# A change to a kernel

A Trainium2 kernel in raw Bass. Each change is traced through the code before it is run; then its result is given, and at the end why.

## The inputs

From the reference program:

~~~python
D_MODEL = 1024
BATCH = 1
SEQ = 512
DEPTH = 1
CHUNK = 64
D_RNN = 1024
RNN_BLOCKS = 16
RNN_BLOCK_DIM = D_RNN // RNN_BLOCKS
CONV_WIDTH = 4
LRU_C = 8.0
N_HEADS = 16
N_KV_HEADS = 4
HEAD_DIM = 64
D_ATTN = N_HEADS * HEAD_DIM
D_KV = N_KV_HEADS * HEAD_DIM
IDX_HEADS = 8
IDX_DIM = 64
TOPK_MAX = 256
D_FF = 4 * D_MODEL
N_BRANCHES = 2
EPS = 1e-6
SPLITS = (D_RNN, D_RNN, D_ATTN, D_KV, D_KV, IDX_HEADS * IDX_DIM, IDX_DIM, IDX_HEADS, N_BRANCHES * D_MODEL)
D_IN = D_RNN + D_RNN + D_ATTN + D_KV + D_KV + IDX_HEADS * IDX_DIM + IDX_DIM + IDX_HEADS + N_BRANCHES * D_MODEL
MEM_LEN = 256
GLA_HEADS = 4
GLA_DK = 64
GLA_DV = 128
GLA_RANK = 16
GLA_TAU = 16.0
GLA_CHUNK = 64
SWA_HEADS = 8
SWA_KV_HEADS = 2
SWA_DH = 64
WINDOW = 128
REL_BUCKETS = 32
REL_MAX_DIST = 128
CROSS_HEADS = 4
CROSS_DH = D_MODEL // CROSS_HEADS
D_FF_2 = 2816
CONV_WIDTH_2 = 3
GLA_KW = GLA_HEADS * GLA_DK
GLA_VW = GLA_HEADS * GLA_DV
SWA_QW = SWA_HEADS * SWA_DH
SWA_KVW = SWA_KV_HEADS * SWA_DH
def setup_inputs(seed=0):
    out = dict(first_inputs(seed))
    for name, value in second_inputs(seed + 1).items():
        if name != "x":
            out[name + "_2"] = value
    return out
def setup_inputs(seed=0):
    import zlib
    import numpy as np
    out = dict(_drawn_inputs(seed))
    spreads = {}
    factors = {'norm1_w': 3.591,
     'rg_ba': 8.0,
     'rg_bx': 8.0,
     'q_norm_w': 8.0,
     'k_norm_w': 8.0,
     'idx_k_norm_w': 6.307,
     'gate_b': 8.0,
     'norm2_w': 2.814,
     'norm_mix_2': 4.761,
     'b_alpha_2': 3.636,
     'gla_gain_2': 8.0,
     'sinks_2': 45.048,
     'norm_cross_2': 8.0,
     'norm_mem_2': 8.0,
     'norm_ffn_2': 15.76,
     'conv_b_2': 32.405,
     'norm_final_2': 8.076}
    for name, (base, spread) in spreads.items():
        noise = np.random.default_rng([zlib.crc32(name.encode()), seed]).standard_normal(out[name].shape)
        drawn = base * np.exp(spread * noise) if base else spread * noise
        out[name] = __import__('jax').numpy.asarray(drawn.astype(out[name].dtype))
    for name, factor in factors.items():
        out[name] = (out[name] * factor).astype(out[name].dtype)
    return out
~~~

## The kernel

This version passes the check below. Parts that the changes do not touch are left out, as marked.

~~~python
from contextlib import ExitStack
import numpy as np
import concourse.bass as bass
from concourse import mybir
F32 = mybir.dt.float32
F32R = mybir.dt.float32r
BF16 = mybir.dt.bfloat16
I32 = mybir.dt.int32
ALU = mybir.AluOpType
ACT = mybir.ActivationFunctionType
AX = mybir.AxisListType.X
ds = bass.ds
P = 128
T = 512
D = 1024
KT = D // P
QT = T // P
MEM = 256
EPS = 1e-6
SLOTS = 4
PIECES = 4
# ... lines 22 to 33 left out
J_OUT2 = 156
# ... lines 35 to 63 left out
    def did(self, ins):
        ins.then_inc(self.sem, 1)
        self.n += 1
# ... lines 67 to 76 left out
def build(nc, w_all, x_t, mem_t, vecs, consts, rg_w, consts2, row_table, out):
    with ExitStack() as ctx:
        def sb(name, shape, dt=F32):
            return ctx.enter_context(nc.sbuf_tensor(name, shape, dt))
        def sem(name):
            return ctx.enter_context(nc.semaphore(name))
        raw = sb("w_raw", [P, SLOTS, KT * P])
        w_hi = sb("w_hi", [P, SLOTS, KT * P], F32R)
        w_lo = sb("w_lo", [P, SLOTS, KT * P], F32R)
        a_hi = sb("a_hi", [P, KT, T], F32R)
        a_lo = sb("a_lo", [P, KT, T], F32R)
        b_hi = sb("b_hi", [P, KT, T], F32R)
        b_lo = sb("b_lo", [P, KT, T], F32R)
        vec = sb("vec", [P, NVEC])
        cst = sb("cst", [P, 4 * P + 8])
        ident = cst[:, 0:P]
# ... lines 93 to 101 left out
        sq = sb("sq", [P, 2, T])
# ... lines 103 to 105 left out
        arena = sb("arena", [P, 38, T])
        x = arena[:, 30:38, :]
        def tiles(i, n=1):
            return arena[:, i:i + n, :]
        def flat(ap):
            return ap.rearrange("p a b -> p (a b)")
# ... lines 112 to 134 left out
        ra = [arena[:, 17, :], arena[:, 18, :]]
        rt = [arena[:, 8, :], arena[:, 19, :]]
        rgw = flat(tiles(24, 4)).rearrange("p (f c) -> p f c", c=2 * P)
        in2 = tiles(0, 19)
        in2_tile = [12] + list(range(12)) + list(range(13, 19))
        c2 = flat(tiles(27, 2))
        w_alpha = c2[:, 0:256]
        rel_rows = c2[:, 256:384]
        bucket = c2[:, 384:768]
        g_qd = tiles(19, 2)
        g_ki = tiles(23, 2)
        g_ke = tiles(25, 2).rearrange("p a b -> p (a b)").rearrange("p (t c) -> p t c", c=256)
        g_bc = tiles(27, 2)
        g_e = arena[:, 29, :]
        g_vt = [arena[:, i, :].rearrange("p (t c) -> p t c", c=P) for i in (27, 28, 29, 0)]
# ... lines 150 to 160 stand in the diff
        c_k = flat(tiles(8, 4)).rearrange("p (k c) -> p k c", c=MEM)
        c_v = flat(tiles(12, 4)).rearrange("p (e c) -> p e c", c=D)
        c_p = [flat(tiles(i, 2)).rearrange("p (n c) -> p n c", c=MEM) for i in (22, 24)]
        c_pt = [[arena[:, i, :] for i in pair] for pair in ((20, 21), (26, 27), (0, 1), (2, 3))]
        c_vt = flat(tiles(16, 4)).rearrange("p (k c) -> p k c", c=MEM)
        memx = flat(tiles(20, 4)).rearrange("p (k c) -> p k c", c=MEM)
        rstd_m = arena[:, 28, 0:MEM]
        f_u = [flat(tiles(i, 2))[:, 0:PAD + T] for i in (0, 2)]
        f_c = [arena[:, 4, :], arena[:, 5, :]]
        f_s = arena[:, 6, :]
        f_h = arena[:, 7, :]
        o_out = tiles(8, 8)
        job_ps = [ctx.enter_context(nc.psum_tensor(f"job{i}", [P, T], F32)) for i in range(2)]
        s_ps = [ctx.enter_context(nc.psum_tensor(f"score{i}", [P, T], F32)) for i in range(3)]
        t_ps = [ctx.enter_context(nc.psum_tensor(f"turn{i}", [P, T], F32)) for i in range(2)]
        o_ps = ctx.enter_context(nc.psum_tensor("o", [P, T], F32))
# ... lines 177 to 182 left out
        def bank(k):
# ... lines 184 to 186 left out
        raw_landed = [sem(f"raw_landed{i}") for i in range(SLOTS)]
        x_landed = [sem(f"x_landed{i}") for i in range(4)]
        SEMS = {}
        def s(name):
            if name not in SEMS:
                SEMS[name] = sem(name)
            return SEMS[name]
        def vcol(name, i=0, n=1):
            if isinstance(i, int):
                return vec[:, VEC[name] + i:VEC[name] + i + n]
            return vec[:, ds(i + VEC[name], n)]
# ... lines 198 to 201 left out
        def _(sp):
            for sl in range(SLOTS):
                if sl >= 1:
                    sp.wait_ge(x_landed[sl], 16)
                sp.dma_start(raw[:, sl], w_all[sl]).then_inc(raw_landed[sl], 16)
            with sp.Fori(1, J_END // SLOTS) as i:
                for sl in range(SLOTS):
                    sp.wait_ge(s("lo_ready"), i * (SLOTS * PIECES) + (sl + 1 - SLOTS) * PIECES)
                    sp.dma_start(raw[:, sl], w_all[ds(i * SLOTS + sl, 1)].rearrange("a p c -> p (a c)")).then_inc(
# ... lines 211 to 216 left out
        def _(pool):
            with pool.Fori(0, J_END // SLOTS) as i:
                for sl in range(SLOTS):
                    pool.wait_ge(s("hi_ready"), i * SLOTS + (sl + 1))
                    for piece in range(PIECES):
                        c = slice(piece * KT * P // PIECES, (piece + 1) * KT * P // PIECES)
                        nc.gpsimd.tensor_tensor(w_lo[:, sl, c], raw[:, sl, c], w_hi[:, sl, c].bitcast(F32),
                                                ALU.subtract).then_inc(s("lo_ready"), 1)
# ... lines 225 to 232 left out
        w_max = [small[:, 32 + 4 * i:36 + 4 * i] for i in range(2)]
        w_sum = [small[:, 40 + 4 * i:44 + 4 * i] for i in range(2)]
        w_snk = [small[:, 48 + 4 * i:52 + 4 * i] for i in range(2)]
        w_inv = [small[:, 56 + 4 * i:60 + 4 * i] for i in range(2)]
        neg_sinks = small[:, 64:72]
        @block.tensor
        def _(pe):
            mm, tp = nc.tensor.matmul, nc.tensor.transpose
            def block_of(k, kts, hi, lo, n=T, last=7, pieces=False):
                sl, ps = k % SLOTS, bank(k)
                for kt in kts:
                    if pieces and kt % (KT // PIECES) == 0:
                        pe.wait_ge(s("lo_ready"), k * PIECES + kt * PIECES // KT + 1)
# ... lines 246 to 252 left out
            def open_job(k, m=0):
                if not early(k, m):
                    pe.wait_ge(s("lo_ready"), m * (4 * PIECES) + (k + 1) * PIECES)
                if not (isinstance(m, int) and k + 4 * m < 5):
                    pe.wait_ge(s("job_taken"), 4 * m + (k - 1) if k > 6 else 2)
            def job(k, hi, lo, m=0, n=T, last=7, tiles_ready=None):
                open_job(k, m)
                if tiles_ready is None:
                    block_of(k, range(last + 1), hi, lo, n, last, early(k, m)).then_inc(s("job_done"), 1)
                    return
                counts, base = tiles_ready
                for kt in range(last + 1):
                    pe.wait_ge(counts, base + kt + 1)
                    ins = block_of(k, [kt], hi, lo, n, last, early(k, m))
                ins.then_inc(s("job_done"), 1)
# ... lines 268 to 274 left out
            def spread(ps, col, tokens=QT, rows=slice(0, P)):
                for t in range(tokens):
                    ins = mm(ps[rows, t * P:t * P + P],
                             rcol[:, t, col:col + 1].to_broadcast([P, rows.stop - rows.start]),
                             ident, start=True, stop=True)
# ... lines 280 to 427 left out
            with pe.Fori(1, 4) as g:
# ... lines 429 to 431 left out
                with pe.Fori(0, 2) as i:
                    for c in range(4):
                        job(J_FF + 8 + c, a_hi, a_lo, m=g * 4 + i,
                            tiles_ready=(s("flo_ready"), g * 8) if c == 0 else None)
# ... lines 436 to 443 left out
            pe.wait_ge(s("job_taken"), J_IN2 + 1)
            mm(s_ps[2][:, 0:384], rel_rows, bucket, start=True, stop=True).then_inc(s("rel_mm"), 1)
# ... lines 446 to 449 left out
            pe.wait_ge(s("job_taken"), J_IN2 + 9)
# ... lines 451 to 497 left out
            def go_spread(h):
                pe.wait_ge(s("go_inv"), h + 1)
                if h >= 2:
                    pe.wait_ge(s("go_normed"), h - 1)
                spread(job_ps[h % 2], 4 + h).then_inc(s("go_spread"), 1)
            for c2 in range(2):
                pe.wait_ge(s("at_ready"), 2 * c2 + 2)
                if c2 == 1:
# ... lines 506 to 508 left out
                    pe.wait_ge(s("go_ready"), 2)
                    pe.wait_ge(s("go_sq"), 2)
                for half in range(2):
                    h = 2 * c2 + half
                    for t in range(QT):
                        c = slice(t * P, t * P + P)
                        mm((o_ps, s_ps[1])[half][:, c], g_vt[h][:, t, :], g_at[h][:, c], start=t == 0, stop=False,
                           skip_group_check=True)
                for n in range(1, 8):
                    for half in range(2):
                        r = slice(64 * half, 64 * half + 64)
                        c = slice(64 * n, 64 * n + 64)
                        ins = mm((o_ps, s_ps[1])[half][:, c], g_st[r, c2, n, :], g_qd[r, c2, c],
                                 start=False, stop=n == 7, skip_group_check=True)
                        if n == 7:
                            ins.then_inc(s("go_mm"), 1)
            in2_jobs(18, 1)
            go_square_sum(2)
            go_square_sum(3)
            pe.wait_ge(s("job_taken"), J_OUT2)
            go_spread(0)
            go_spread(1)
            for t in range(QT):
                ins = tp(t_ps[0][:, t * P:t * P + P], in2[:, 18, t * P:t * P + P], ident)
            ins.then_inc(s("sv_turned"), 1)
            def bias_band(c):
                mm(t_ps[(c + 1) % 2][:], flip, s_toep[:, 2 * c:2 * c + 2, :], start=True, stop=True).then_inc(
# ... lines 536 to 541 stand in the diff
            for c in (2, 3):
# ... lines 543 to 593 stand in the diff
            for c in range(2, 8):
                job(J_QC + c, b_hi, b_lo)
            job(J_MEM, a_hi, a_lo, n=MEM, tiles_ready=(s("memlo_ready"), 0))
            pe.wait_ge(s("memacc_done"), 8)
            sum_stat(acc, 20, ones2, 2).then_inc(s("norm_sum"), 1)
            norm_job(5, J_MEM + 1, a_hi, a_lo, MEM, 2)
            def cross_scores(c):
                pe.wait_ge(s("job_taken"), J_MEM + 2 * c + 2)
                if c >= 2:
                    pe.wait_ge(s("cr_exp"), 4 * (c - 1))
                for q in range(QT):
                    for e in range(2):
                        ins = mm(banks[c % 2][q // 2][:, q % 2 * 256:q % 2 * 256 + 256],
# ... lines 607 to 609 left out
            def turn_values(c):
                pe.wait_ge(s("job_taken"), J_MEM + 8 + 2 * c + 2)
# ... lines 612 to 628 left out
            def cross_values(c):
                pe.wait_ge(s("cv_ready"), c + 1)
                for k in range(2):
                    if c >= 1:
                        pe.wait_ge(s("clo_ready"), 2 * c + k - 1)
                    else:
                        pe.wait_ge(s("job_taken"), J_OC - 1 + k)
# ... lines 636 to 672 left out
            k, done = J_FF2, 0
            for gi, g in enumerate(FF2_GROUPS):
# ... lines 675 to 683 left out
                k, done = k + 2 * g, done + g
                open_job(k)
                for kt in range(g - 2):
                    pe.wait_ge(s("hlo_ready"), done - g + kt + 1)
# ... lines 688 to 690 left out
                for kt in (g - 2, g - 1):
                    pe.wait_ge(s("hlo_ready"), done - g + kt + 1)
                    ins = block_of(k, [kt], a_hi, a_lo, last=g - 1)
                ins.then_inc(s("job_done"), 1)
                block_of(k + 1, range(g - 2, g), a_hi, a_lo, last=g - 1).then_inc(s("job_done"), 1)
# ... lines 696 to 708 left out
        def _(act):
            fn = nc.scalar.activation
            def split(k, m=0):
                sl = k % SLOTS
                act.wait_ge(raw_landed[sl], 16 * m + 16 * (k // SLOTS + 1))
                if not (isinstance(m, int) and k + 4 * m < SLOTS):
                    act.wait_ge(s("job_done"), 4 * m + (k - 3))
                fn(w_hi[:, sl], raw[:, sl], ACT.Copy).then_inc(s("hi_ready"), 1)
# ... lines 717 to 727 left out
            def prep(n, f, name, hi):
                square_tile(n, f, x[:, f, :])
                fn(hi[:, f, :], x[:, f, :], ACT.Copy, scale=vcol(name, f)).then_inc(s("xhi_ready"), 1)
# ... lines 731 to 764 left out
            fn(iw, t_ps[1][:].rearrange("p (t c) -> p t c", c=P)[:, :, 64:72], ACT.Copy,
               scale=float((64 ** -0.5) * (8 ** -0.5))).then_inc(s("iw_ready"), 1)
# ... lines 767 to 797 left out
            def conv_head(f):
# ... lines 799 to 802 left out
                fn(rc[u], rx[u][:, PAD:PAD + T], ACT.Identity, scale=vcol("conv_w", f + 24),
                   bias=vcol("conv_b", f)).then_inc(s("conv_head"), 1)
# ... lines 805 to 869 left out
            for p in range(8):
# ... lines 871 to 881 left out
                fn(gate, gate, ACT.Tanh, scale=0.5, bias=scol(48, p)).then_inc(s("gate_ready"), 1)
                take_turned(p)
                act.wait_ge(s("att_pv"), p + 1)
                fn(y_att[:, p, :], o_ps[:], ACT.Copy).then_inc(s("att_out"), 1)
# ... lines 886 to 888 left out
            with act.Fori(0, 2) as i:
                for c in range(4):
                    split(J_G1 + 3 + c, i)
                    fn(at(b_hi, i * 4 + c), at(y_att, i * 4 + c), ACT.Copy).then_inc(s("yhi_ready"), 1)
                    act.wait_ge(s("job_taken"), i * 4 + (J_G1 + c + 1))
                    fn(at(sg1, i * 4 + c), at(sg1, i * 4 + c), ACT.Tanh, scale=0.5,
                       bias=scol(56, i * 4 + c)).then_inc(s("sg_ready"), 1)
            with act.Fori(0, 2) as i:
                for c in range(4):
                    split(J_OA + 3 + c, i)
                    act.wait_ge(s("mix_ready"), i * 4 + (c + 1))
                    fn(at(a_hi, i * 4 + c), at(mix, i * 4 + c), ACT.Copy, scale=0.5).then_inc(s("mhi_ready"), 1)
            for f in range(8):
                split(J_OUT + 3 + f)
                act.wait_ge(s("job_taken"), J_OUT + f + 1)
                prep(1, f, "norm2", b_hi)
            def ff_hidden(c, g, i):
                n = g * 8 + i * 4 + (c + 1)
                act.wait_ge(s("job_taken"), g * 16 + i * 4 + (J_FF + c + 1))
# ... lines 908 to 933 left out
            for f in range(8):
                split(J_FF + 59 + f)
                act.wait_ge(s("job_taken"), J_FF + 57 + f)
# ... lines 937 to 944 left out
            fn(row_sb[:, 0:384], s_ps[2][:, 0:384], ACT.Copy).then_inc(s("rel_row"), 1)
# ... lines 946 to 948 left out
            for c in range(2):
                act.wait_ge(s("z_min"), c + 1)
                fn(sq[:, c, :], s_ps[c][:], ACT.Abs, bias=vcol("b_alpha", c)).then_inc(s("gla_ln"), 1)
            act.wait_ge(s("gla_ln"), 2)
            for c in range(2):
                fn(sq[:, c, :], sq[:, c, :], ACT.Exp, scale=-1.0).then_inc(s("gla_ln"), 1)
            act.wait_ge(s("gla_ln"), 4)
            for c in range(2):
                fn(sq[:, c, :], sq[:, c, :], ACT.Ln, bias=1.0).then_inc(s("gla_ln"), 1)
            split(J_IN2 + 8)
            act.wait_ge(s("row_stored"), 16)
            for c in range(2):
# ... lines 961 to 963 left out
                else:
                    act.wait_ge(s("g_end_ready"), 1)
                    fn(g_dec, g_end, ACT.Exp, scale=1 / 16).then_inc(s("gla_dec"), 1)
                fn(g_e, g_bc[:, c, :], ACT.Exp, scale=1 / 16).then_inc(s("gla_exp"), 1)
                fn(sq[:, 0, :], g_bc[:, c, :], ACT.Exp, scale=-1 / 16).then_inc(s("gla_exp"), 1)
                act.wait_ge(s("gla_left"), c + 1)
                fn(sq[:, 1, :], sq[:, 1, :], ACT.Exp, scale=1 / 16).then_inc(s("gla_exp"), 1)
# ... lines 971 to 974 left out
            for h in range(4):
                if h == 2:
                    split(J_IN2 + 14)
                act.wait_ge(s("gv_turned"), h + 1)
                fn(g_vt[h], t_ps[h % 2][:].rearrange("p (t c) -> p t c", c=P), ACT.Copy).then_inc(
                    s("gvt_ready"), 1)
            split(J_IN2 + 15)
            for c in range(2):
                act.wait_ge(s("gk_turned"), c + 1)
                fn(g_ke[:, :, c * P:c * P + P], t_ps[c][:].rearrange("p (t c) -> p t c", c=P),
                   ACT.Copy).then_inc(s("get_ready"), 1)
            for k in range(16, 20):
                split(J_IN2 + k)
                if k == 17:
                    act.wait_ge(s("job_taken"), J_IN2 + 13)
                    for h in range(4):
# ... lines 991 to 997 stand in the diff
            def go_square_root(h):
                act.wait_ge(s("go_sum"), h + 1)
                fn(rcol[:, :, 4 + h], go_sums[h][:, :, 0], ACT.Sqrt, scale=1.0 / P, bias=eps).then_inc(s("go_root"), 1)
            go_take(0)
            go_take(1)
            go_square_root(0)
            split(J_IN2 + 20)
            go_square_root(1)
            go_take(2)
            go_take(3)
            split(J_IN2 + 21)
            act.dma_start(s_toep, bass.AP(row_table.tensor, 0, [[1, P], [384, 8], [1, 256]])).then_inc(
                s("toep_landed"), 16)
            go_square_root(2)
            go_square_root(3)
            def bias_copy(c):
                act.wait_ge(s("bias_mm"), c + 1)
                fn(s_bias[:, 2 * c:2 * c + 2, :], t_ps[(c + 1) % 2][:].rearrange("p (h c) -> p h c", c=256),
# ... lines 1016 to 1060 stand in the diff
            norm_root(4)
            split(J_QC + 4)
            take_rstd(4)
            act.wait_ge(s("mem_landed"), 16)
            act.wait_ge(s("acc_done"), 32)
            for f in range(8):
                if f < 6:
                    split(J_QC + 5 + f)
                if f >= 2:
                    act.wait_ge(s("memacc_done"), f - 1)
                fn(sq[:, f % 2, 0:MEM], memx[:, f, :], ACT.Square).then_inc(s("memsq"), 1)
                fn(a_hi[:, f, 0:MEM], memx[:, f, :], ACT.Copy, scale=vcol("mem", f)).then_inc(s("memhi"), 1)
            split(J_MEM + 3)
# ... lines 1074 to 1079 left out
            def cross_exp(c):
                act.wait_ge(s("cr_max"), c + 1)
                for q in range(QT):
                    fn(c_p[c % 2][:, q, :], bank2[c % 2][q // 2][:, q % 2 * 256:q % 2 * 256 + 256], ACT.Exp,
                       bias=w_max[c % 2][:, q:q + 1], scale=1 / 16,
# ... lines 1085 to 1090 left out
            def take_turned(c):
                for e in range(2):
                    act.wait_ge(s("cr_turn"), 2 * c + e + 1)
                    fn(c_pt[c][e], t_ps[e][:], ACT.Copy).then_inc(s("cr_pt"), 1)
            def take_values(c):
                act.wait_ge(s("cv_turned"), c + 1)
                fn(c_v[:, :, 2 * c * P:(2 * c + 2) * P], t_ps[0][:].rearrange("p (e c) -> p e c", c=2 * P),
                   ACT.Copy).then_inc(s("cv_ready"), 1)
            def high_values(c):
                for k in range(2):
                    act.wait_ge(s("cr_pv"), 2 * c + k + 1)
                    fn(a_hi[:, 2 * c + k, :], job_ps[k][:], ACT.Copy).then_inc(s("chi_ready"), 1)
# ... lines 1103 to 1133 left out
            for f in range(8):
                split(J_OC + 3 + f)
                act.wait_ge(s("job_taken"), J_OC + f + 1)
                prep(4, f, "ffn", b_hi)
            def ff2_pair(p, job0, i, f, m):
                for u in range(2):
                    act.wait_ge(s("job_taken"), i * 4 + (job0 + u + 1))
                    col = i * 2 + (22 * u + p)
                    fn(f_c[u], f_u[u][:, PAD:PAD + T], ACT.Identity, scale=vcol("conv_w2", col + 88),
                       bias=vcol("conv_b2", col)).then_inc(s("f_head"), 1)
# ... lines 1144 to 1146 left out
                fn(at(a_hi, i * 2 + f), f_h, ACT.Copy).then_inc(s("hhi_ready"), 1)
            k, done = J_FF2, 0
            for gi, g in enumerate(FF2_GROUPS):
# ... lines 1150 to 1163 left out
                k, done = k + 2 * g, done + g
# ... lines 1165 to 1181 left out
        def _(dve):
            v = nc.vector
            st = Steps(dve, s("dve_step"))
            did, settle = st.did, st.wait
            def stt(out_, a, sc, b, op0=ALU.mult, op1=ALU.mult):
                return v.scalar_tensor_tensor(out=out_, in0=a, scalar=sc, in1=b, op0=op0, op1=op1)
            def tt(out_, a, b, op):
                return v.tensor_tensor(out_, a, b, op)
            def ts(out_, a, s1, s2=None, op0=ALU.mult, op1=ALU.bypass):
                if s2 is None:
                    return v.tensor_scalar(out_, a, s1, None, op0)
                return v.tensor_scalar(out_, a, s1, s2, op0, op1)
            def done(k, m=0):
                dve.wait_ge(s("job_done"), 4 * m + (k + 1))
# ... lines 1196 to 1209 left out
            def prep(n, f, name, hi, lo):
                add_square(n, f)
                lo_part(n, f, name, hi, lo)
# ... lines 1213 to 1423 left out
            def add_to_x(k, f):
                done(k)
                tt(x[:, f, :], x[:, f, :], job_ps[k % 2][:], ALU.add).then_inc(s("job_taken"), 1)
                dve.wait_ge(s("job_taken"), k + 1)
# ... lines 1428 to 1431 left out
            def ff_hidden(c, g, i):
# ... lines 1433 to 1437 left out
                stt(act_t[:, c % 2, :], job_ps[k % 2][:], 0.0, rstd[:], ALU.max, ALU.mult).then_inc(
# ... lines 1439 to 1442 left out
            def ff_down(c, g, i):
                done(J_FF + 8 + c, g * 4 + i)
                xf = at(x, i * 4 + c)
                tt(xf, xf, job_ps[(J_FF + c) % 2][:], ALU.add).then_inc(s("job_taken"), 1)
# ... lines 1447 to 1466 left out
            def take_in2(first, n=1):
                for k in range(first, first + n):
                    take(J_IN2 + k, in2[:, in2_tile[k], :])
# ... lines 1470 to 1472 left out
            for c in range(2):
                ts(g_bc[:, c, :], s_ps[c][:], vcol("b_alpha", c), 0.0, ALU.add, ALU.min).then_inc(
# ... lines 1475 to 1496 left out
            for c in range(2):
# ... lines 1498 to 1500 left out
                tt(sq[:, 1, :].rearrange("p (n c) -> p n c", c=64),
                   g_end[:, c, :].unsqueeze(2).to_broadcast([P, 8, 64]), bc8, ALU.subtract).then_inc(
# ... lines 1503 to 1505 left out
                tt(g_ki[:, c, :], in2[:, 2 + c, :], sq[:, 0, :], ALU.mult).then_inc(s("g_ki_ready"), 1)
# ... lines 1507 to 1509 left out
                tt(in2[:, 2 + c, :], in2[:, 2 + c, :], sq[:, 1, :], ALU.mult).then_inc(s("gk_end"), 1)
# ... lines 1511 to 1515 left out
            for h in range(4):
# ... lines 1517 to 1519 left out
                v.copy_predicated(g_at[h].rearrange("p (t c) -> p t c", c=P),
                                  in_chunk.bitcast(I32).unsqueeze(1).to_broadcast([P, QT, P]),
                                  (s_ps + s_ps)[h][:].rearrange("p (t c) -> p t c", c=P)).then_inc(
                    s("at_ready"), 1)
            dve.wait_ge(s("gla_dec"), 1)
            for n in range(7):
                dve.wait_ge(s("state_mm"), n // 2 + 1)
                if n >= 1:
                    dve.wait_ge(s("state_taken"), n)
                    settle()
                if n in (2, 4, 6):
                    take_in2(12 + n // 2)
                for h in range(4):
                    r = slice(64 * (h % 2), 64 * (h % 2) + 64)
                    new, add = g_st[r, h // 2, n + 1, :], t_ps[n % 2][r, h * P:h * P + P]
                    if n == 0:
                        ins = v.tensor_copy(new, add)
                    else:
                        ins = stt(new, g_st[r, h // 2, n, :], g_dec[r, h // 2, n:n + 1], add, ALU.mult, ALU.add)
# ... lines 1539 to 1613 stand in the diff
                dve.wait_ge(s("memsq"), f + 1)
                if f == 0:
                    v.tensor_copy(acc[:, 0:MEM], sq[:, 0, 0:MEM]).then_inc(s("memacc_done"), 1)
                else:
                    dve.wait_ge(s("memacc_done"), f)
                    tt(acc[:, 0:MEM], acc[:, 0:MEM], sq[:, f % 2, 0:MEM], ALU.add).then_inc(s("memacc_done"), 1)
                dve.wait_ge(s("memhi"), f + 1)
                stt(a_lo[:, f, 0:MEM], memx[:, f, :], vcol("mem", f), a_hi[:, f, 0:MEM].bitcast(F32), ALU.mult,
                    ALU.subtract).then_inc(s("memlo_ready"), 1)
            norm_inverse(5, 2)
            def cross_max(c):
                dve.wait_ge(s("cr_mm"), c + 1)
                for b in range(2):
                    did(v.tensor_reduce(w_max[c % 2][:, 2 * b:2 * b + 2],
                                        banks[c % 2][b][:].rearrange("p (q c) -> p q c", c=MEM), AX, ALU.max))
                settle()
                ts(w_max[c % 2], w_max[c % 2], -1.0 / 16).then_inc(s("cr_max"), 1)
            def cross_inverse(c):
                dve.wait_ge(s("cr_exp"), 4 * c + 4)
                v.reciprocal(w_inv[c % 2], w_sum[c % 2]).then_inc(s("cr_inv"), 1)
# ... lines 1634 to 1667 left out
            def ff2_pair(p, job0, i, f, m):
                for u in range(2):
                    take(job0 + u, f_u[u][:, PAD:PAD + T], m=i)
                    dve.wait_ge(s("job_taken"), i * 4 + (job0 + u + 1))
                    for j in range(2):
                        dve.wait_ge(s("f_head"), i * 4 + (2 * m + u + 1)) if j == 0 else settle()
# ... lines 1674 to 1680 left out
                tt(f_h, f_s, f_c[1], ALU.mult).then_inc(s("f_prod"), 1)
                dve.wait_ge(s("hhi_ready"), i * 2 + (m + 1))
                dve.wait_ge(s("f_prod"), i * 2 + (m + 1))
                tt(at(a_lo, i * 2 + f), f_h, at(a_hi, i * 2 + f).bitcast(F32), ALU.subtract).then_inc(
                    s("hlo_ready"), 1)
            k, before = J_FF2, 0
            for gi, g in enumerate(FF2_GROUPS):
# ... lines 1688 to 1690 left out
                first = 1 if gi == 0 else 0
# ... lines 1692 to 1697 left out
                if gi < len(FF2_GROUPS) - 1:
                    with dve.Fori(0, 2) as i:
                        for c in range(4):
                            done(k + c, i)
                            xf = at(x, i * 4 + c)
                            tt(xf, xf, job_ps[(k + c) % 2][:], ALU.add).then_inc(s("job_taken"), 1)
# ... lines 1704 to 1712 left out
            for f in range(8):
                stt(o_out[:, f, :], x[:, f, :], vcol("final", f), t_ps[0][:]).then_inc(s("out_ready"), 1)
def pack(w, cols=None):
    k, c = w.shape
    if c % P:
        w = np.concatenate([w, np.zeros((k, P - c % P), w.dtype)], axis=1)
    return w.reshape(k // P, P, -1, P).transpose(2, 1, 0, 3).reshape(-1, P, k)
# ... lines 1720 to 1722 left out
    return np.stack([a, b], axis=1).reshape((-1,) + a.shape[1:])
def layout(i):
# ... lines 1725 to 1727 left out
    rx, rg, q, k, v, iq, ik, iw, g = np.split(w, cuts, axis=1)
    heads = [h for t in range(8) for h in heads_of_tile(t)]
    q = q.reshape(D, 16, 64)[:, heads].reshape(D, D)
    w_oa = i["w_o_attn"][0].reshape(16, 64, D)[heads].reshape(D, D)
    ff_in = pack(i["w_ff_in"][0])
    ff_out = i["w_ff_out"][0]
    jobs = [pack(np.concatenate([ik, iw], axis=1)), pack(iq), pack(k), pack(q),
            interleave(pack(rx), pack(rg)), pack(v), interleave(pack(g[:, :D]), pack(i["w_o_rnn"][0])), pack(g[:, D:]),
            pack(w_oa), pack(i["w_out"][0])]
    for n in range(4):
        jobs += [ff_in[8 * n:8 * n + 8], pack(ff_out[D * n:D * n + D])]
    w2 = i["w_in_2"][0]
    gq, gk, gv, gr, ga, sq, sk, sv = np.split(w2, np.cumsum((256, 256, 512, 512, 16, 512, 128)), axis=1)
    swa = [t + 4 * half for t in range(4) for half in range(2)]
# ... lines 1742 to 1749 stand in the diff
    for g8 in FF2_GROUPS:
        jobs.append(interleave(up[n:n + g8], up[22 + n:22 + n + g8]))
        rows = down[P * n:P * (n + g8)]
        rows = np.concatenate([rows, np.zeros((D - rows.shape[0], D), f32)], axis=0)
        jobs.append(pack(rows))
        n += g8
    w_all = np.concatenate(jobs, axis=0)
    assert w_all.shape == (J_END, P, D), w_all.shape
    two = lambda a: np.concatenate([a, a])[:, None]
    vecs = [columns(i["norm1_w"][0]), columns(i["conv_w"][0].reshape(-1)), columns(i["conv_b"][0]),
            columns(i["rg_ba"][0]), columns(i["rg_bx"][0]), columns(i["rg_lambda"][0]), two(i["q_norm_w"][0]),
            two(i["k_norm_w"][0]), two(i["idx_k_norm_w"][0]), columns(i["gate_b"][0].reshape(-1)),
            columns(i["norm2_w"][0]), columns(i["norm_mix_2"][0]), columns(i["b_alpha_2"][0]),
            i["gla_gain_2"][0][:, None], np.broadcast_to(i["sinks_2"][0], (P, 8)), columns(i["norm_cross_2"][0]),
# ... lines 1764 to 1774 left out
    first = (p < 64) + 0 * np.arange(64)
# ... lines 1776 to 1808 left out
~~~

## The check

Each version is built for the chip and then run in the instruction-level simulator with its race detector on. The run must end, and the outputs must be finite and agree with the reference within bounds. A version can fail by a data race, a semaphore race, a deadlock, NaN or inf, wrong values, a read of memory that it has not written, or a refusal by the build. The simulator fills memory that was never written with NaN and refuses most reads of bytes that still belong to an earlier tile. The race detector takes semaphore waits and drains, with what follows from them, as order. Queue order serves between TensorE's matmuls and transposes, except in the row-tile case below; on another engine it does not order a compute instruction's write after an earlier compute instruction's read, whatever the distance. It also counts as data races, when nothing orders them, two engines on one PSUM bank and 32-partition quadrant, reads included; two matmuls from different row tiles of one tiling mode into one bank and quadrant; and two Pool instructions in which different Q7 cores both read or both write the same 16 partitions, the cores being counted from each operand's start partition. A wait on an engine's compute instruction covers its earlier compute instructions. Most reads of SBUF or PSUM bytes last written under another tensor's name are refused, padding included.

## Change 1, to the kernel above

~~~diff
--- before.py
+++ after.py
@@ -150,11 +150,12 @@
         g_st = flat(tiles(4, 4)).rearrange("p (a n c) -> p a n c", a=2, c=P)
         g_at = [arena[:, i, :] for i in (1, 2, 3, 12)]
         g_o = tiles(23, 4)
-        s_kz = tiles(2, 2)
-        s_vz = tiles(17, 2).rearrange("p g (t c) -> p g t c", c=P)
+        s_k = arena[:, 17, :]
+        s_v = arena[:, 18, :].rearrange("p (t c) -> p t c", c=P)
         s_bias = flat(tiles(4, 4)).rearrange("p (h c) -> p h c", c=256)
         s_toep = flat(tiles(19, 4)).rearrange("p (h c) -> p h c", c=256)
-        s_p = [flat(tiles(i, 2)).rearrange("p (n c) -> p n c", c=256) for i in (19, 21)]
+        s_p = [[[arena[:, i, :].rearrange("p (n c) -> p n c", c=256) for i in head] for head in heads]
+               for heads in (((19, 20), (21, 22)), ((2, 3), (12, 29)))]
         s_pt = [flat(tiles(i, 2)).rearrange("p (n c) -> p n c", c=P) for i in (27, 0)]
         row_sb = arena[:, 29, :]
         c_q = tiles(0, 8)
@@ -536,6 +537,7 @@
                     s("bias_mm"), 1)
             pe.wait_ge(s("toep_landed"), 16)
             pe.wait_ge(s("go_root"), 4)
+            pe.wait_ge(s("go_ready"), 4)
             bias_band(0)
             pe.wait_ge(s("swa_values"), 1)
             bias_band(1)
@@ -543,51 +545,90 @@
                 pe.wait_ge(s("bias_ready"), c - 1)
                 bias_band(c)
             banks = ((s_ps[0], s_ps[1]), (s_ps[2], o_ps))
-            def swa_scores(n):
-                t, half = n // 2, n % 2
-                if n >= 2:
-                    pe.wait_ge(s("swa_max"), 4 * (n - 1))
+            def swa_scores(t):
+                if t >= 1:
+                    pe.wait_ge(s("swa_max"), 8 * t)
                 for b in range(QT):
                     k0 = max(b - 1, 0) * P
                     c0 = b % 2 * 256 + (P if b == 0 else 0)
-                    ins = mm(banks[n % 2][b // 2][:, c0:b % 2 * 256 + 256], in2[:, 13 + t, b * P:b * P + P],
-                             s_kz[:, half, k0:(b + 1) * P], start=True, stop=True)
-                ins.then_inc(s("swa_mm"), 1)
-            pe.wait_ge(s("swa_keys"), 1)
+                    for half in range(2):
+                        r = slice(64 * half, 64 * half + 64)
+                        ins = mm(banks[half][b // 2][:, c0:b % 2 * 256 + 256], in2[r, 13 + t, b * P:b * P + P],
+                                 s_k[r, k0:(b + 1) * P], start=True, stop=True)
+                    if b % 2 == 1:
+                        ins.then_inc(s("swa_mm"), 1)
+            def swa_turn(t, half, c):
+                n = 4 * t + 2 * half + c
+                pe.wait_ge(s("swa_prob"), n + 1)
+                pe.wait_ge(s("swa_pt"), n)
+                for b in (2 * c, 2 * c + 1):
+                    for e in range(2):
+                        if b == 0 and e == 0:
+                            continue
+                        ins = tp(t_ps[0][:, (b % 2 * 2 + e) * P:(b % 2 * 2 + e + 1) * P],
+                                 s_p[t % 2][half][c][:, b % 2, e * P:e * P + P], ident)
+                ins.then_inc(s("swa_turn"), 1)
+            def swa_values(t):
+                pe.wait_ge(s("swa_pt"), 4 * t + 4)
+                if t >= 1:
+                    pe.wait_ge(s("y2lo_ready"), 4 + t)
+                for kb in range(QT):
+                    last = min(kb + 2, QT)
+                    for half in range(2):
+                        r = slice(64 * half, 64 * half + 64)
+                        ins = mm(t_ps[1][r, kb * P:last * P], s_v[:, kb, r],
+                                 s_pt[half][:, 2 * kb + 1:2 * kb + 1 + last - kb, :], start=kb == 0,
+                                 stop=kb == 3, skip_group_check=True)
+                ins.then_inc(s("swa_pv"), 1)
+            def half_job(j, c, kts):
+                sl = (J_OUT2 + j) % SLOTS
+                for kt in kts:
+                    f = j // 4 * 4 + kt
+                    pe.wait_ge(s("y2lo_ready"), f + 1)
+                    w = slice((4 * c + kt) * P, (4 * c + kt) * P + P)
+                    mm(job_ps[c][:], w_hi[:, sl, w], a_hi[:, f, :], start=kt == 0, stop=False)
+                    mm(job_ps[c][:], w_hi[:, sl, w], a_lo[:, f, :], start=False, stop=False)
+                    ins = mm(job_ps[c][:], w_lo[:, sl, w], a_hi[:, f, :], start=False, stop=kt == 3)
+                return ins
+            def open_half(j, c):
+                if c == 0:
+                    pe.wait_ge(s("lo_ready"), (J_OUT2 + j + 1) * PIECES)
+                    pe.wait_ge(s("half_taken"), j)
+                else:
+                    pe.wait_ge(s("job_taken"), J_OUT2 + j)
             swa_scores(0)
-            swa_scores(1)
-            swa_scores(2)
             go_spread(2)
             go_spread(3)
-            for n in range(8):
-                t, half = n // 2, n % 2
-                pe.wait_ge(s("swa_prob"), 2 * n + 2)
-                if n >= 1:
-                    pe.wait_ge(s("swa_pt"), 2 * n)
-                for c in range(2):
-                    for b in (2 * c, 2 * c + 1):
-                        for e in range(2):
-                            if b == 0 and e == 0:
-                                continue
-                            ins = tp(t_ps[c][:, (b % 2 * 2 + e) * P:(b % 2 * 2 + e + 1) * P],
-                                     s_p[n % 2][:, b, e * P:e * P + P], ident)
-                    ins.then_inc(s("swa_turn"), 1)
-                if n < 5:
-                    swa_scores(n + 3)
-                pe.wait_ge(s("swa_pt"), 2 * n + 2)
-                if n == 0:
-                    pe.wait_ge(s("go_normed"), 4)
-                if half == 0 and t >= 2:
-                    pe.wait_ge(s("y2lo_ready"), 3 + t)
-                for kb in range(QT):
-                    last = min(kb + 2, QT)
-                    ins = mm(job_ps[t % 2][:, kb * P:last * P], s_vz[:, half, kb, :],
-                             s_pt[n % 2][:, 2 * kb + 1:2 * kb + 1 + last - kb, :], start=half == 0 and kb == 0,
-                             stop=half == 1 and kb == 3, skip_group_check=True)
-                ins.then_inc(s("swa_pv"), 1)
-            job(J_OUT2, a_hi, a_lo, tiles_ready=(s("y2lo_ready"), 0))
-            for c in range(1, 8):
-                job(J_OUT2 + c, a_hi, a_lo)
+            pe.wait_ge(s("go_normed"), 4)
+            for t in range(4):
+                open_half(t, 0)
+                half_job(t, 0, (0, 1))
+                if t >= 1:
+                    swa_values(t - 1)
+                if t < 3:
+                    swa_scores(t + 1)
+                swa_turn(t, 0, 0)
+                half_job(t, 0, (2, 3)).then_inc(s("half_done"), 1)
+                swa_turn(t, 0, 1)
+                open_half(t, 1)
+                half_job(t, 1, (0, 1))
+                swa_turn(t, 1, 0)
+                half_job(t, 1, (2,))
+                swa_turn(t, 1, 1)
+                half_job(t, 1, (3,)).then_inc(s("job_done"), 1)
+            swa_values(3)
+            for j in range(4, 8):
+                open_half(j, 0)
+                if j == 4:
+                    half_job(j, 0, (0, 1, 2))
+                    open_half(j, 1)
+                    half_job(j, 1, (0, 1, 2))
+                    half_job(j, 0, (3,)).then_inc(s("half_done"), 1)
+                    half_job(j, 1, (3,)).then_inc(s("job_done"), 1)
+                    continue
+                half_job(j, 0, range(4)).then_inc(s("half_done"), 1)
+                open_half(j, 1)
+                half_job(j, 1, range(4)).then_inc(s("job_done"), 1)
             job(J_QC, b_hi, b_lo, tiles_ready=(s("xlo_ready"), 24))
             norm_sum(3)
             norm_job(4, J_QC + 1, b_hi, b_lo)
@@ -991,7 +1032,6 @@
                         fn(in2[:, 8 + h, :], in2[:, 8 + h, :], ACT.Silu).then_inc(s("gr_silu"), 1)
             def go_take(h):
                 act.wait_ge(s("go_mm"), h + 1)
-                fn(g_o[:, h, :], (o_ps, s_ps[1])[h % 2][:], ACT.Copy).then_inc(s("go_ready"), 1)
                 if h >= 2:
                     act.wait_ge(s("go_sum"), h - 1)
                 fn(sq[:, h % 2, :], (o_ps, s_ps[1])[h % 2][:], ACT.Square).then_inc(s("go_sq"), 1)
@@ -1016,45 +1056,55 @@
                    ACT.Copy, scale=8.0).then_inc(s("bias_ready"), 1)
             bias_copy(0)
             act.wait_ge(s("sv_turned"), 1)
-            act.wait_ge(s("swa_zero"), 1)
-            v4 = t_ps[0][:].rearrange("p (t c) -> p t c", c=P)
-            fn(s_vz[:, 0, :, 0:64], v4[:, :, 0:64], ACT.Copy)
-            fn(s_vz[:, 1, :, 64:128], v4[:, :, 64:128], ACT.Copy).then_inc(s("swa_values"), 1)
+            fn(s_v, t_ps[0][:].rearrange("p (t c) -> p t c", c=P), ACT.Copy).then_inc(s("swa_values"), 1)
             for c in range(1, 4):
                 bias_copy(c)
-            def swa_exp(n):
-                t, half = n // 2, n % 2
+            def swa_exp(t, half):
                 head = t + 4 * half
                 for b in range(QT):
                     c = slice(P if b == 0 else 0, 256)
-                    act.wait_ge(s("swa_max"), 4 * n + b + 1)
-                    fn(s_p[half][:, b, c], s_p[half][:, b, c], ACT.Exp, bias=w_max[half][:, b:b + 1], scale=-1.0,
+                    pp = s_p[t % 2][half][b // 2][:, b % 2, c]
+                    act.wait_ge(s("swa_max"), 8 * t + 4 * half + b + 1)
+                    fn(pp, pp, ACT.Exp, bias=w_max[half][:, b:b + 1], scale=-1.0,
                        accum_out=w_sum[half][:, b:b + 1]).then_inc(s("swa_exp"), 1)
                 fn(w_snk[half], w_max[half], ACT.Exp, bias=vcol("sinks", head)).then_inc(s("swa_exp"), 1)
-            swa_exp(0)
-            swa_exp(1)
-            for n in range(8):
-                act.wait_ge(s("swa_turn"), 2 * n + 1)
-                if n >= 2:
-                    act.wait_ge(s("swa_pv"), n - 1)
-                fn(s_pt[n % 2][:, 1:4, :], t_ps[0][:, P:T].rearrange("p (b c) -> p b c", c=P),
-                   ACT.Copy).then_inc(s("swa_pt"), 1)
-                act.wait_ge(s("swa_turn"), 2 * n + 2)
-                fn(s_pt[n % 2][:, 4:8, :], t_ps[1][:].rearrange("p (b c) -> p b c", c=P),
-                   ACT.Copy).then_inc(s("swa_pt"), 1)
-                if n < 6:
-                    swa_exp(n + 2)
-                if n < 2:
-                    for f in (2 * n, 2 * n + 1):
-                        act.wait_ge(s("go_normed"), f + 1)
-                        fn(a_hi[:, f, :], g_o[:, f, :], ACT.Copy).then_inc(s("y2hi"), 1)
-                if n % 2 == 1:
-                    act.wait_ge(s("swa_pv"), n + 1)
-                    fn(a_hi[:, 4 + n // 2, :], job_ps[n // 2 % 2][:], ACT.Copy).then_inc(s("y2hi"), 1)
-            for f in range(8):
-                split(J_OUT2 + 3 + f)
-                act.wait_ge(s("job_taken"), J_OUT2 + f + 1)
-                prep(3, f, "cross", b_hi)
+            def take_turn(t, half):
+                for c in range(2):
+                    n = 4 * t + 2 * half + c
+                    act.wait_ge(s("swa_turn"), n + 1)
+                    if t >= 1:
+                        act.wait_ge(s("swa_pv"), t)
+                    first = 1 - c
+                    fn(s_pt[half][:, 4 * c + first:4 * c + 4, :],
+                       t_ps[0][:, first * P:T].rearrange("p (b c) -> p b c", c=P), ACT.Copy).then_inc(s("swa_pt"), 1)
+            def y2_high(f):
+                if f < 4:
+                    act.wait_ge(s("go_normed"), f + 1)
+                    fn(a_hi[:, f, :], g_o[:, f, :], ACT.Copy).then_inc(s("y2hi"), 1)
+                else:
+                    act.wait_ge(s("swa_pv"), f - 3)
+                    fn(a_hi[:, f, :], t_ps[1][:], ACT.Copy).then_inc(s("y2hi"), 1)
+            y2_high(0)
+            y2_high(1)
+            swa_exp(0, 0)
+            swa_exp(0, 1)
+            y2_high(2)
+            y2_high(3)
+            for t in range(4):
+                split(J_OUT2 + 3 + t)
+                if t >= 1:
+                    y2_high(3 + t)
+                for half in range(2):
+                    take_turn(t, half)
+                    if t < 3:
+                        swa_exp(t + 1, half)
+            y2_high(7)
+            for j in range(4, 8):
+                split(J_OUT2 + 3 + j)
+                act.wait_ge(s("half_taken"), j + 1)
+                prep(3, 2 * j - 8, "cross", b_hi)
+                act.wait_ge(s("job_taken"), J_OUT2 + j + 1)
+                prep(3, 2 * j - 7, "cross", b_hi)
             act.wait_ge(s("y2lo_ready"), 8)
             act.dma_start(memx, mem_t.rearrange("k p t -> p k t")).then_inc(s("mem_landed"), 16)
             split(J_QC + 3)
@@ -1539,75 +1589,99 @@
                     if h < 3:
                         did(ins)
                 ins.then_inc(s("state_taken"), 1)
-            take_in2(16, 3)
+            def go_take(h):
+                dve.wait_ge(s("go_mm"), h + 1)
+                dve.wait_ge(s("gr_silu"), h + 1)
+                stt(g_o[:, h, :], (o_ps, s_ps[1])[h % 2][:], vcol("gla"), in2[:, 8 + h, :]).then_inc(s("go_ready"), 1)
+            take_in2(16)
+            go_take(0)
+            go_take(1)
+            take_in2(17)
+            go_take(2)
+            go_take(3)
+            take_in2(18)
             for h in range(4):
                 dve.wait_ge(s("go_root"), h + 1)
                 v.reciprocal(rcol[:, :, 4 + h], rcol[:, :, 4 + h]).then_inc(s("go_inv"), 1)
-            did(v.memset(s_kz, 0.0))
-            settle()
-            did(v.tensor_copy(s_kz[0:64, 0, :], in2[0:64, 17, :]))
-            v.tensor_copy(s_kz[64:128, 1, :], in2[64:128, 17, :]).then_inc(s("swa_keys"), 1)
-            dve.wait_ge(s("sv_turned"), 1)
-            dve.wait_ge(s("swa_keys"), 1)
-            v.memset(s_vz, 0.0).then_inc(s("swa_zero"), 1)
             def go_norm(h):
                 dve.wait_ge(s("go_spread"), h + 1)
-                did(stt(g_o[:, h, :], g_o[:, h, :], vcol("gla"), job_ps[h % 2][:]))
-                dve.wait_ge(s("gr_silu"), h + 1)
-                settle()
-                tt(g_o[:, h, :], g_o[:, h, :], in2[:, 8 + h, :], ALU.mult).then_inc(s("go_normed"), 1)
+                dve.wait_ge(s("go_ready"), h + 1)
+                tt(g_o[:, h, :], g_o[:, h, :], job_ps[h % 2][:], ALU.mult).then_inc(s("go_normed"), 1)
             did(ts(neg_sinks, vcol("sinks", 0, 8), -1.0))
             dve.wait_ge(s("bias_ready"), 4)
             settle()
             banks = ((s_ps[0], s_ps[1]), (s_ps[2], o_ps))
-            def swa_max(n):
-                t, half = n // 2, n % 2
-                head, pp, bank = t + 4 * half, s_p[half], banks[half]
+            def swa_max(t, half):
+                head = t + 4 * half
                 bias = s_bias[:, head, :]
-                dve.wait_ge(s("swa_mm"), n + 1)
-                if n >= 2:
-                    dve.wait_ge(s("swa_turn"), 2 * (n - 1))
                 for b in range(QT):
+                    if b % 2 == 0:
+                        dve.wait_ge(s("swa_mm"), 2 * t + b // 2 + 1)
                     c = slice(P if b == 0 else 0, 256)
-                    v.tensor_tensor_reduce(pp[:, b, c], bank[b // 2][:, b % 2 * 256 + c.start:b % 2 * 256 + 256],
+                    v.tensor_tensor_reduce(s_p[t % 2][half][b // 2][:, b % 2, c],
+                                           banks[half][b // 2][:, b % 2 * 256 + c.start:b % 2 * 256 + 256],
                                            bias[:, c], -0.125, neg_sinks[:, head:head + 1], ALU.add, ALU.min,
                                            w_max[half][:, b:b + 1]).then_inc(s("swa_max"), 1)
-            def swa_inverse(n):
-                half = n % 2
-                dve.wait_ge(s("swa_exp"), 5 * n + 5)
+            def swa_inverse(t, half):
+                dve.wait_ge(s("swa_exp"), 10 * t + 5 * half + 5)
                 did(tt(w_inv[half], w_sum[half], w_snk[half], ALU.add))
                 settle()
                 did(v.reciprocal(w_inv[half], w_inv[half]))
                 settle()
-                pp = s_p[half]
-                tt(pp[:, 1:4, :], pp[:, 1:4, :], w_inv[half][:, 1:4].unsqueeze(2).to_broadcast([P, 3, 256]),
-                   ALU.mult).then_inc(s("swa_prob"), 1)
-                ts(pp[:, 0, P:256], pp[:, 0, P:256], w_inv[half][:, 0:1]).then_inc(s("swa_prob"), 1)
+                for b in range(QT):
+                    pp = s_p[t % 2][half][b // 2][:, b % 2, P if b == 0 else 0:256]
+                    ins = ts(pp, pp, w_inv[half][:, b:b + 1])
+                    if b % 2 == 1:
+                        ins.then_inc(s("swa_prob"), 1)
+                    else:
+                        did(ins)
             def y2_low(f):
                 dve.wait_ge(s("y2hi"), f + 1)
-                tt(a_lo[:, f, :], g_o[:, f, :] if f < 4 else job_ps[f % 2][:], a_hi[:, f, :].bitcast(F32),
+                tt(a_lo[:, f, :], g_o[:, f, :] if f < 4 else t_ps[1][:], a_hi[:, f, :].bitcast(F32),
                    ALU.subtract).then_inc(s("y2lo_ready"), 1)
-            swa_max(0)
+            def add_half(j, c):
+                f = 2 * (j % 4) + c
+                if c == 0:
+                    dve.wait_ge(s("half_done"), j + 1)
+                else:
+                    done(J_OUT2 + j)
+                tt(x[:, f, :], x[:, f, :], job_ps[c][:], ALU.add).then_inc(
+                    s("half_taken") if c == 0 else s("job_taken"), 1)
             go_norm(0)
             go_norm(1)
-            swa_max(1)
-            swa_inverse(0)
+            swa_max(0, 0)
             go_norm(2)
-            swa_max(2)
             go_norm(3)
-            for n in range(1, 8):
-                swa_inverse(n)
-                if n in (2, 3):
-                    y2_low(2 * n - 4)
-                    y2_low(2 * n - 3)
-                if n in (4, 5, 6):
-                    y2_low(n)
-                if n < 6:
-                    swa_max(n + 2)
+            y2_low(0)
+            y2_low(1)
+            swa_max(0, 1)
+            y2_low(2)
+            y2_low(3)
+            for t in range(4):
+                swa_inverse(t, 0)
+                swa_inverse(t, 1)
+                if t >= 1:
+                    add_half(t - 1, 1)
+                    y2_low(3 + t)
+                if t < 3:
+                    swa_max(t + 1, 0)
+                add_half(t, 0)
+                if t < 3:
+                    swa_max(t + 1, 1)
+            add_half(3, 1)
             y2_low(7)
-            for f in range(8):
-                add_to_x(J_OUT2 + f, f)
-                prep(3, f, "cross", b_hi, b_lo)
+            for j in range(4, 8):
+                for c in range(2):
+                    f = 2 * (j % 4) + c
+                    if j == 4 and c == 0:
+                        dve.wait_ge(s("half_taken"), 4)
+                        dve.wait_ge(s("job_taken"), J_OUT2 + 4)
+                    add_half(j, c)
+                    if c == 0:
+                        dve.wait_ge(s("half_taken"), j + 1)
+                    else:
+                        dve.wait_ge(s("job_taken"), J_OUT2 + j + 1)
+                    prep(3, f, "cross", b_hi, b_lo)
             norm_inverse(4)
             for f in range(8):
                 take(J_QC + f, c_q[:, f, :])
@@ -1742,8 +1816,11 @@
     sq = sq.reshape(D, 8, 64)[:, swa].reshape(D, 512)
     wo2 = i["w_out_2"][0]
     wo2 = np.concatenate([wo2[:512], wo2[512:].reshape(8, 64, D)[swa].reshape(512, D)], axis=0)
-    jobs += [pack(a) for a in (ga, gq, gk, gv, gr, sq, sk, sv, wo2, i["w_q_c_2"][0], i["w_k_c_2"][0],
-                               i["w_v_c_2"][0], i["w_o_c_2"][0])]
+    jobs += [pack(a) for a in (ga, gq, gk, gv, gr, sq, sk, sv)]
+    out2 = pack(wo2)
+    for rows in (slice(0, 512), slice(512, 1024)):
+        jobs.append(np.concatenate([out2[0::2, :, rows], out2[1::2, :, rows]], axis=2))
+    jobs += [pack(a) for a in (i["w_q_c_2"][0], i["w_k_c_2"][0], i["w_v_c_2"][0], i["w_o_c_2"][0])]
     up = pack(i["w_up_2"][0])
     down = i["w_down_2"][0]
     n = 0
~~~

### Trace

1. The diff, hunk by hunk.
 - Layout: `s_kz`/`s_vz` become `s_k` (tile 17) and `s_v` (tile 18). `s_p` becomes two sets, tiles 19-22 and 2, 3, 12, 29.
 - PE head: `go_ready` >= 4 is added before `bias_band(0)`.
 - PE body: scores per t with K=64 row halves, turns in `t_ps[0]`, values in `t_ps[1]`. OUT2 becomes 8 double half-jobs in `job_ps[0]`/`job_ps[1]`, with `half_done` and `half_taken`.
 - ACT `go_take`: the Copy of the PSUM output into `g_o` goes, the Square stays.
 - ACT tail: `s_v` copy, `take_turn`, `y2_high`, and `prep` gated by `half_taken`/`job_taken`.
 - DVE: a new `go_take` with `stt` from PSUM, a shorter `go_norm`, new `swa_max`, `swa_inverse` and `add_half`.
 - Host: OUT2 weights regrouped as pairs of columns by half of the rows.

2. Layout. `s_k` is the tile into which `take_in2(17)` writes. PE has passed `wait_ge(s("job_taken"), J_OUT2)` before `go_spread(0)`, so all 19 in2 jobs are taken before the scores. For `s_v`, PE's transposes of tile 18 increment `sv_turned`, ACT waits for it and overwrites, and PE waits `swa_values` 1. Both names view `arena`, so no foreign tensor name is involved.
 Tiles 2, 3 and 12 held `g_at` and tile 29 held `g_vt[2]`. Their PE readers end with `go_mm` 4, and DVE waits `go_mm` 4 in `go_take(3)` before `swa_max(1, ...)`. That closes the overlap.

3. Scores. Half 0 reads rows 0-63 into `s_ps[0]`, `s_ps[1]`; half 1 reads rows 64-127 into `s_ps[2]`, `o_ps`. Do two row tiles meet in a bank? `banks[half]` keeps them apart. `swa_mm` gains 2 per t, and DVE waits 2t+1 then 2t+2: at t=0, 1 and 2; at t=3, 7 and 8. For t=1 PE waits `swa_max` 8, which is all eight reductions of t=0.

4. Values. `t_ps[1][r, ...]` uses two column tiles with K=128. kb=0 writes columns 0:256 with start; kb=1 adds on 128:256 and overwrites 256:384; kb=3 ends at 512. A start clears the bits in the quadrants it writes, and the halves occupy different quadrants, so they do not disturb each other. ACT reads the bank and gives `y2hi`, then DVE reads after `y2hi`; PE's next values wait for `y2lo_ready` 4+t. At t=1 that is 5, the low part of f=4. These three are in order.

5. ACT and DVE on the attention output of the first part. ACT now runs
 `act.wait_ge(s("go_mm"), h + 1)`, for h>=2 also `go_sum` h-1, then
 `fn(sq[:, h % 2, :], (o_ps, s_ps[1])[h % 2][:], ACT.Square)`.
 DVE runs `dve.wait_ge(s("go_mm"), h + 1)`, `dve.wait_ge(s("gr_silu"), h + 1)`, then
 `stt(g_o[:, h, :], (o_ps, s_ps[1])[h % 2][:], ...)`.
 For h=0 both read all of `o_ps`, 128 partitions, and both are released by `go_mm` 1.

6. Does something else order the two reads? `gr_silu` is incremented by ACT's Silu, issued before `go_take(0)`, so it says nothing of the Square. DVE's `take_in2(16)` waits for `job_done` of J_IN2+16, whose weights come from a split that also precedes `go_take(0)`. From DVE to ACT, the Square of h=0 waits for neither `go_ready` nor a later `job_taken`. For h=1 the same holds on `s_ps[1]`. For h=2, `go_sum` 1 comes from PE after the first squares; DVE's `take_in2(17)` needs only job 17, while ACT's intervening `split(J_IN2 + 20)` needs `job_done` J_IN2+17, which is job 16. Neither leads across. The old code had both reads on ACT, so the removed Copy was what kept the bank to one engine.

7. Is read against read harmless? The Trainium skill's page on PSUM says that ScalarE and VectorE on one bank and quadrant collide with reads included, and that colliding readers mostly get wrong data. The check counts it as a data race. The finding stands at h=0.

8. The PE side of that bank. For c2=1 PE waits `go_ready` 2 and `go_sq` 2, and before the scores `go_root` 4 and `go_ready` 4, so PE writes are ordered after both readers. The fault lies only between the two readers.

9. Operands of the new `stt`: one PSUM tensor, one SBUF tensor, a pointer scalar, and an fp32 output in SBUF, which is legal. The product gla × silu × output is then multiplied by the spread inverse root in `go_norm`, so the algebra matches the old form.

10. Half-jobs. j=0..3 contract rows 0-511 (f = kt), j=4..7 rows 512-1023 (f = 4+kt). The host puts column 2j in bytes 0:512 of the job's elements and 2j+1 in 512:1024, matching `(4 * c + kt) * P`. `add_half` adds to x[2(j%4)+c]. The second pass re-reads x after `half_taken` 4 and `job_taken` J_OUT2+4. At j=4 the two accumulations sit in two banks, so their interleaving is safe.

11. Hand-over to J_QC. J_QC = 156+8 = 164. `open_job(164)` waits `job_taken` 163, and `job` waits `xlo_ready` 25 for kt=0. Now `job_ps[0]` holds half c=0 of j=7, read by `add_half(7, 0)` and signalled by `half_taken` 8. `job_taken` 163 is already met by `open_half(7, 1)`, and `xlo_ready` 25 comes at j=4. ACT's split of J_QC happens at j=5, before any wait for `half_taken` 8. So if `bank(164)` is `job_ps[0]`, PE's first matmul is not ordered after DVE's read. The body of `bank` is left out; the old `add_to_x` with `job_ps[k % 2]` fits parity. This is a likely second race, later than step 6.

12. Deadlock. At t=0 PE needs `y2lo_ready` 1 and 2 for `half_job(0, 0, (0, 1))`. DVE gives them after `go_norm` 0-3 and `swa_max(0, 0)`; ACT gives `y2hi` 1 and 2 before its exps. `swa_max(0, 0)` needs `swa_mm` 2, and `swa_scores(0)` is already issued. `add_half(0, 0)` needs `half_done` 1, after turn (0,0,0), whose `swa_prob` 1 precedes it. At the last trip `swa_values(3)` needs `swa_pt` 16 and `y2lo_ready` 7; DVE issues `y2_low(6)` at t=3 before `add_half(3, 0)`. No cycle shows.

13. Softmax buffers. `w_sum` and `w_max` of a half are rewritten for t+1 after `swa_inverse(t, ...)` waited for the exps. ACT's exp for t+1 waits for `swa_max` of t+1, which follows those inverses on DVE. No fault appears there.

14. Weighing. The ACT Square and the DVE `stt` read `o_ps` after the same `go_mm` 1, with no chain between them. It is present on every schedule in which order is taken from waits, and comes before the possible J_QC race. Forecast: the race detector reports a PSUM bank conflict between ACT and DVE.

Verdict before the run: it fails with a data race (chance of passing: 3 in 100).

### Result

The version failed with a data race.

~~~text
PsumBankConflict: PSUM bank conflict (core 0): DVE READ(o) and the earlier Activation READ(o) both use PSUM bank 7, partitions 0-31, and nothing orders them: the earlier instruction is Activation instruction #574 and engine DVE is only synchronized with Activation instructions through #568.
Prior Instruction I-7895 : ACT Activation wait:S[go_mm]>=1 out=[dt.float32@sq_set:[[1024, 128], [1, 512]]] in=[dt.float32@o_set:[[512, 128], [1, 512]], 0, 1, 0] func=ActivationFunctionType.Square  update:S[go_sq]++1
Current Instruction I-10814 : DVE TensorScalarPtr wait:S[gr_silu]>=1 out=[dt.float32@arena_set+11776:[[19456, 128], [1, 512]]] in=[dt.float32@o_set:[[512, 128], [1, 512]], dt.float32@vec_set+109:[[326, 128], [1, 1]], dt.float32@arena_set+4096:[[19456, 128], [1, 512]]] op0=AluOpType.mult reverse0=False op1=AluOpType.mult reverse1=False apply_transpose=False is_tensor_scalar_addr=False is_scalar_tensor_tensor=True is_tensor_tensor_scan=False negate_second_output=False  update:S[go_ready]++1
~~~

## Trying a fix

Steps 5 and 6 found it: the message's earlier Activation READ is `go_take(0)`'s Square, its DVE READ the new `stt`, both on `o`. DVE must wait for `go_sq`. Step 11's likely hand-over gap before `J_QC` needs `half_taken` 8.

~~~diff
--- before.py
+++ after.py
@@ -630,4 +630,5 @@
                 open_half(j, 1)
                 half_job(j, 1, range(4)).then_inc(s("job_done"), 1)
+            pe.wait_ge(s("half_taken"), 8)
             job(J_QC, b_hi, b_lo, tiles_ready=(s("xlo_ready"), 24))
             norm_sum(3)
@@ -1593,4 +1594,5 @@
                 dve.wait_ge(s("go_mm"), h + 1)
                 dve.wait_ge(s("gr_silu"), h + 1)
+                dve.wait_ge(s("go_sq"), h + 1)
                 stt(g_o[:, h, :], (o_ps, s_ps[1])[h % 2][:], vcol("gla"), in2[:, 8 + h, :]).then_inc(s("go_ready"), 1)
             take_in2(16)
~~~

Each `stt` now follows the Square of its own `h`, and PE rewrites the pair of banks after both readers. ACT's first two Squares need nothing from DVE's `go_take`; the last two need `go_ready` 2, already given, so no cycle appears. `half_taken` 8 comes from `add_half(7, 0)`, whose `half_done` 8 precedes the new wait. Left-out lines and a fault hidden behind the first remain the risk; a pass is likely. Chance of passing: 77 in 100.

The patched version passed the check.

The run confirms that the patched version passes the check; it was not run on a chip. Waiting for `go_sq` cures the fault: each `stt` starts after its Square, and the direct PSUM read stays. It gives up the overlap of the two reads; ACT's `go_take` waiting for `go_ready` could order them too. The `half_taken` hunk rests on a guess at the left-out body of `bank`, and no run tested it alone.

## Why change 1 failed

The Trainium skill's page on PSUM supplies the rule: two engines on one bank and quadrant collide, reads included. Before the change the Copy and the Square both stood on ACT, so one engine did all the reading of each output bank. On a chip the fault shows when the reads overlap: that page reports an error status and mostly wrong data for colliding readers.

The trace in hindsight. The forecast before the first run was right, and steps 5 to 7 decided it. Step 10 is false where it says "column 2j" for the job's first half: `out2[0::2]` gives four jobs per row half, so it is column 2(j%4), 0 at j=4. Its "bytes 0:512" is false too: the slices `(4 * c + kt) * P` count elements, so the halves are elements 0:512 and 512:1024. Step 11 rested on the left-out body of `bank` and called the J_QC race likely. The failing run settles nothing there, and the patched version waits for `half_taken` 8, so its pass does not settle it either.

To carry over. When a change puts two accesses to one PSUM bank and quadrant on different engines, reads included, look for a wait or a chain of waits that orders the two accesses themselves; a shared producer wait such as `go_mm` does not.
